# A change to a kernel

A Trainium2 kernel in raw Bass. Each change is traced through the code before it is run; then its result is given, and at the end why.

## The inputs

From the reference program:

~~~python
D_MODEL = 2048
BATCH = 1
SEQ = 256
DEPTH = 2
DEC_BATCH = 8
DEC_SEQ = 4
PAST_LEN = 1024
PAGE_SIZE = 128
D_A = D_MODEL // 2
A_GROUPS = 8
A_CHUNK = 128
B_HEADS = 8
B_HEAD_DIM = (D_MODEL // 2) // B_HEADS
D_B = B_HEADS * B_HEAD_DIM
MOBA_BLOCK = 256
MOBA_TOPK = 3
Q_BLOCK = 128
D_C = D_MODEL
CONV_W = 31
N_AB = (DEPTH + 1) // 2
N_CONV = DEPTH // 2
EPS = 1e-6
NEG = -1e30
kernel_name = 'hybrid_chunkmlp_moba_conformer_decode_step'
_drawn_inputs = setup_inputs
def setup_inputs(seed: int = 0) -> dict:
    key = jax.random.key(seed)
    ks = jax.random.split(key, 32)
    f = jnp.float32
    n_pages = PAST_LEN // PAGE_SIZE
    n_phys = (DEC_BATCH * n_pages * 5) // 4
    nrm = lambda k, s, sc: jax.random.normal(k, s, f) * sc
    d_ab_in = 3 * D_A + 4 * D_B
    perm = jax.random.permutation(ks[5], n_phys)[:DEC_BATCH * n_pages]
    return {
        'x_prompt': nrm(ks[0], (BATCH, SEQ, D_MODEL), 1.0),
        'x_sample': nrm(ks[1], (DEC_BATCH, DEC_SEQ, D_MODEL), 1.0),
        'cache_b_k': nrm(ks[2], (N_AB, n_phys, PAGE_SIZE, B_HEADS, B_HEAD_DIM), 1.0),
        'cache_b_v': nrm(ks[3], (N_AB, n_phys, PAGE_SIZE, B_HEADS, B_HEAD_DIM), 1.0),
        'state_c_conv': nrm(ks[4], (N_CONV, DEC_BATCH, CONV_W - 1, D_C), 0.5),
        'page_table': perm.reshape(DEC_BATCH, n_pages).astype(jnp.int32),
        'c_prompt': nrm(ks[6], (BATCH, D_MODEL), 1.0),
        'c_sample': nrm(ks[7], (DEC_BATCH, D_MODEL), 1.0),
        'ada_w': nrm(ks[8], (DEPTH, D_MODEL, 3 * D_MODEL), 0.5 * D_MODEL ** -0.5),
        'ada_b': nrm(ks[9], (DEPTH, 3 * D_MODEL), 0.01),
        'norm_g': 1.0 + nrm(ks[10], (DEPTH, D_MODEL), 0.05),
        'ab_w_in': nrm(ks[11], (N_AB, D_MODEL, d_ab_in), D_MODEL ** -0.5),
        'a_ln_g': 1.0 + nrm(ks[12], (N_AB, D_A), 0.05),
        'a_ln_b': nrm(ks[13], (N_AB, D_A), 0.05),
        'a_ws': nrm(ks[14], (N_AB, A_GROUPS, A_CHUNK, A_CHUNK), A_CHUNK ** -0.5),
        'a_bs': 1.0 + nrm(ks[15], (N_AB, A_GROUPS, A_CHUNK), 0.1),
        'ab_w_out': nrm(ks[16], (N_AB, D_A + D_B, D_MODEL), (D_A + D_B) ** -0.5),
        'c_w_in': nrm(ks[17], (N_CONV, D_MODEL, 3 * D_C), D_MODEL ** -0.5),
        'c_conv_w': nrm(ks[18], (N_CONV, CONV_W, D_C), CONV_W ** -0.5),
        'c_conv_b': nrm(ks[19], (N_CONV, D_C), 0.01),
        'c_ln_g': 1.0 + nrm(ks[20], (N_CONV, D_C), 0.05),
        'c_ln_b': nrm(ks[21], (N_CONV, D_C), 0.05),
        'c_w_out': nrm(ks[22], (N_CONV, D_C, D_MODEL), D_C ** -0.5),
        'final_norm_g': 1.0 + nrm(ks[23], (D_MODEL,), 0.05),
    }
def setup_inputs(seed=0):
    import zlib
    import numpy as np
    out = dict(_drawn_inputs(seed))
    spreads = {}
    factors = {'ada_b': 3.653, 'a_bs': 5.728, 'c_conv_b': 8.0, 'c_ln_g': 8.0, 'c_ln_b': 8.0}
    for name, (base, spread) in spreads.items():
        noise = np.random.default_rng([zlib.crc32(name.encode()), seed]).standard_normal(out[name].shape)
        drawn = base * np.exp(spread * noise) if base else spread * noise
        out[name] = __import__('jax').numpy.asarray(drawn.astype(out[name].dtype))
    for name, factor in factors.items():
        out[name] = (out[name] * factor).astype(out[name].dtype)
    return out
~~~

## The kernel

This version passes the check below. Parts that the changes do not touch are left out, as marked.

~~~python
from contextlib import ExitStack
import concourse.bass as bass
from concourse import mybir
F32 = mybir.dt.float32
F32R = mybir.dt.float32r
I32 = mybir.dt.int32
ACT = mybir.ActivationFunctionType
ALU = mybir.AluOpType
AX = mybir.AxisListType
P = 128
D = 2048
KC = D // P
SEQ = 256
NS, DS = 8, 4
SR0 = SEQ
R = SEQ + NS * DS
HEADS, HD = 8, 128
# ... lines 18 to 23 left out
CW = 31
HALO = CW - 1
NC9 = 1 + NS
EPS = 1e-6
# ... lines 28 to 30 left out
PAIRS_QKV, PAIRS_REST, PAIRS_OUT, PAIRS_AB, PAIRS_Z = 12, 16, 8, 16, 8
P_AB = PAIRS_QKV + PAIRS_REST + PAIRS_OUT
P_Z = P_AB + PAIRS_AB
P_OUT1 = P_Z + PAIRS_Z
NQKV = 4 * PAIRS_QKV
JO = NQKV + 16 + 16 - P_AB
X_AB, A_AB = 36, 20
TAPROWS = 72
EXPOS = HALO + DS
def trunk(nc, x_prompt, x_sample, cache_k, cache_v, state_conv, page_table, c_prompt, c_sample, ada_w, ada_b,
# ... lines 41 to 52 left out
    yp_v = y_prompt[0]
# ... lines 54 to 59 left out
    with ExitStack() as ctx:
        def sb(name, shape, dt=F32):
            return ctx.enter_context(nc.sbuf_tensor(name, shape, dt))
        def sem(name):
            return ctx.enter_context(nc.semaphore(name))
        XT = sb("XT", [P, KC, R])
        HH = sb("HH", [P, KC, R], F32R)
        HL = sb("HL", [P, KC, R], F32R)
# ... lines 68 to 74 left out
        ADA = sb("ADA", [P, 48, NC9])
        VT = sb("VT", [P, 208])
        IDENT = sb("IDENT", [P, P])
        ONES = sb("ONES", [P, P])
        SCR = sb("SCR", [P, 3 * R])
        CWT = sb("CWT", [P, KC, CW])
        RT = sb("RT", [P, 4])
        PS = ctx.enter_context(nc.psum_tensor("PS", [P, 8, 512], F32))
        ACC = [0, 1, 2, 3]
        M0, M1, M2, M3 = 4, 5, 6, 7
        RB = SCR[:, 0:R]
# ... lines 86 to 90 left out
        V_CB, V_CLNG, V_CLNB = VT[:, 48:64], VT[:, 64:80], VT[:, 80:96]
        V_FIN = VT[:, 96:112]
        V_ADAB = VT[:, 112:208]
        def A(lo, n, parts=P):
            return ACTS[0:parts, lo:lo + n]
        def chunks(first, n):
            return A(first * R, n * R).rearrange("p (c r) -> p c r", r=R)
        Q, K, V = chunks(0, 8), chunks(8, 8), chunks(16, 8)
# ... lines 99 to 113 left out
        HOFF = KC * (SEQ + HALO + NS * EXPOS)
        HF = A(HOFF, KC * R).rearrange("p (c r) -> p c r", r=R)
# ... lines 116 to 125 left out
        KT = A(6912, 4096).rearrange("p (b j h n) -> p b j h n", b=2, j=4, h=2)
# ... lines 127 to 136 left out
        WST = A(7936, 1024).rearrange("p (g t) -> p g t", g=GC)
        W4 = A(8960, 128)
        BSB = A(13824, 1024).rearrange("p (g t) -> p g t", g=GC)
        MIXS = SCR[:, R:R + 256].rearrange("p (g s t) -> p g s t", g=GC, s=NS)
        MIXT = SCR[:, R + 256:R + 512].rearrange("p (g s t) -> p g s t", g=GC, s=NS)
# ... lines 142 to 148 stand in the diff
        s_rows = [sem(f"rows_loaded{t}") for t in range(3)]
        s_cz = sem("crow_zeroed")
        s_vec = sem("vectors_loaded")
        s_ptab = sem("page_table_loaded")
        s_ident = sem("identity_built")
# ... lines 154 to 161 left out
        cl_rdy, ln_mean, ln_y, ln_r, ln_s, ln_z, f_cpa, f_cpd, s_fin = (sem(n) for n in (
# ... lines 163 to 167 left out
        acc_free = sem("acc_free")
        x_rdy = [sem(f"x_rdy{c}") for c in range(4)]
        x_used = [sem(f"x_used{c}") for c in range(4)]
        ada_cp, ada_tr, ada_done = sem("ada_copied"), sem("ada_turned"), sem("ada_done")
        s_sq, s_sqmm = sem("squares_ready"), sem("squares_summed")
        s_hf, s_hh, s_hl = sem("rows_normalised"), sem("input_hi"), sem("input_lo")
        s_act, s_dve, s_pool = sem("act_chain"), sem("dve_chain"), sem("pool_chain")
        s_stat, s_root = sem("statistic_ready"), sem("root_ready")
# ... lines 176 to 188 left out
        o_row, o_tr, o_cp = sem("o_row"), sem("o_turned"), sem("o_copied")
        g_ws, g_wst, g_wsc, g_act, g_vt, g_mix, g_bs = (sem("ws_masked"), sem("ws_turned"), sem("ws_copied"),
            sem("gate_acts"), sem("va_turned"), sem("mixed"), sem("bs_loaded"))
        st_ld, st_tr, st_cp = sem("state_loaded"), sem("state_turned"), sem("state_copied")
        s_ex, s_tap = sem("taps_spread"), sem("taps_done")
# ... lines 194 to 200 stand in the diff
        x_sq, x_diag, x_rb, s_sc = sem("x_row_squares"), sem("x_factors_spread"), sem("x_factors_summed"), sem("scale_ready")
        s_cw, s_cwt = sem("conv_weights_loaded"), sem("conv_weights_turned")
        s_xn = sem("x_times_factor")
        s_out = sem("outputs_stored")
        s_zero = sem("halo_zeroed")
# ... lines 206 to 211 left out
        def link(eng, who, ins):
            chain_n[who] += 1
            ins.then_inc(chain_sem[who], 1)
            eng.wait_ge(chain_sem[who], chain_n[who])
        def bc(ap, shape):
            return ap.to_broadcast(shape)
        def part(ap):
            return ap.rearrange("p c (s i) -> p c s i", i=DS)
        def store(eng, dst, src):
            eng.dma_start(dst, src).then_inc(s_out, 16)
# ... lines 222 to 236 left out
        def hi(act, i):
# ... lines 238 to 240 left out
            act.activation(WHI[:, i % 4], WRAW[:, i % 4], ACT.Copy).then_inc(w_hi, 1)
        def lo(eng, i):
            c = i % 4
            eng.wait_ge(w_hi, i + 1)
            eng.tensor_tensor(WLO[:, c], WRAW[:, c], WHI[:, c].bitcast(F32), ALU.subtract).then_inc(w_lo[c], 1)
# ... lines 246 to 255 left out
        def rest_part(pe, n, g, read=None):
            i, job, c, kk = 48 + n, 48 + n // 4, n % 4, g // 2
            if g == 0:
                if c == 0:
                    pe.wait_ge(acc_free, job - 1)
# ... lines 261 to 267 left out
        def out_chunk(pe, y):
            i, q, h = 112 + y, y // 2, y % 2
            if h == 0:
                pe.wait_ge(acc_free, 64 + q - 1)
            pe.wait_ge(w_lo[i % 4], i // 4 + 1)
            for kk in range(4):
                k = 8 * (q // 8) + 4 * h + kk
                pe.wait_ge(s_hl, KC + k + 1)
# ... lines 276 to 280 left out
                sp.wait_ge(w_lo[c], p)
                sp.dma_start(WRAW[:, c], w_v[:, 4 * c:4 * c + 4, col:col + 256]).then_inc(w_raw[c], 16)
        def split_hi4(act, p):
            for c in range(4):
                hi(act, 4 * p + c)
# ... lines 286 to 292 stand in the diff
                pe.wait_ge(s_hl, inputs + 4 * c + 4)
                for kk in range(4):
                    for n in range(2):
# ... lines 296 to 301 stand in the diff
            if x:
                sp.wait_ge(x_used[c], x)
            layer, col = (0, 512 * (a // 2 + 4 * (a % 2))) if a < 8 else (0, 512 * a) if a < 12 else (1, 512 * (a - 12))
            for half in range(2):
# ... lines 306 to 311 left out
        def ada_sum(pe, x, a, bank):
            if a:
                pe.wait_ge(ada_done, a)
            for c in range(4):
                pe.wait_ge(x_rdy[c], need(x + 1, c))
                for kk in range(4):
                    last = pe.matmul(PS[32 * kk:32 * kk + 32, bank, :], CT[:, 4 * c + kk, :],
                                     XR[:, c, kk * 512:(kk + 1) * 512], start=c == 0, stop=c == 3)
                last.then_inc(x_used[c], 1)
        def ada_copy(act, x, a, bank):
# ... lines 322 to 324 left out
            act.activation(ADAS, PS[:, bank, :], ACT.Copy).then_inc(ada_cp, 1)
        def ada_turn(pe, a):
            pe.wait_ge(ada_cp, a + 1)
            for m in range(4):
                last = pe.transpose(PS[:, M1, m * P:(m + 1) * P], ADAS[:, m * P:(m + 1) * P], IDENT[:])
            last.then_inc(ada_tr, 1)
        def ada_home(dve, a):
            b, layer = (a // 2 + 4 * (a % 2), 0) if a < 8 else (a, 0) if a < 12 else (a - 12, 1)
            dve.wait_ge(ada_tr, a + 1)
            dst = ADA[:, 4 * b:4 * b + 4, :]
            src = PS[:, M1, :].rearrange("p (m j r) -> p m r j", m=4, j=4)[:, :, 0:NC9, :]
            dve.tensor_reduce(dst, src, AX.X, ALU.add).then_inc(ada_part, 1)
            dve.wait_ge(ada_part, a + 1)
            bias = V_ADAB[:, 48 * layer + 4 * b:48 * layer + 4 * b + 4]
            dve.tensor_tensor(dst, dst, bc(bias.unsqueeze(2), [P, 4, NC9]), ALU.add).then_inc(ada_done, 1)
        def scale_times_gain(dve, layer):
            sc = ADA[:, 16:32, :]
            link(dve, "dve", dve.tensor_scalar(sc, sc, 1.0, None, ALU.add))
            link(dve, "dve", dve.tensor_tensor(sc, sc, bc(V_NORM[:, 16 * layer:16 * layer + 16].unsqueeze(2), [P, 16, NC9]), ALU.mult))
        def add_gated(dve, used, parity, n, seq):
# ... lines 345 to 351 left out
            for x in range(2):
                xt = XT[:, n + x, 0:SEQ]
# ... lines 354 to 356 left out
            dve.tensor_tensor(xs, acc, xs, ALU.add).then_inc(s_res, 1)
            dve.wait_ge(s_res, seq + 1)
            dve.sem_inc(acc_free, 1)
        def root(act, n):
            act.wait_ge(s_stat, n)
            act.activation(RB, RB, ACT.Sqrt).then_inc(s_root, 1)
        def lo_part(dve, src, k, dst, count):
            dve.wait_ge(s_hh, count + 1)
            dve.tensor_tensor(HL[:, dst, :], src[:, k, :], HH[:, dst, :].bitcast(F32), ALU.subtract).then_inc(s_hl, 1)
        def start_act(act):
# ... lines 367 to 369 left out
            act.dma_start(CROW[1:NC9, :], c_sample).then_inc(s_crow, 16)
# ... lines 371 to 373 left out
            for t, rows in ((norm_g.rearrange("l (k p) -> (l k) p", p=P), 32),
# ... lines 375 to 380 left out
                act.dma_start(VROWS1[at:at + rows, :], t).then_inc(s_vec, 16)
# ... lines 382 to 386 left out
            act.wait_ge(s_ident, 3)
# ... lines 388 to 412 left out
        def start_pe(pe):
# ... lines 414 to 424 left out
            pe.transpose(PS[:, M2, 112:208], VROWS2, IDENT[0:96, 0:96]).then_inc(s_setup_pe, 1)
# ... lines 426 to 432 left out
            pe.transpose(PS[:, M2, 0:P], ROWSEED, IDENT[:]).then_inc(s_setup_pe, 1)
# ... lines 434 to 440 left out
        def x_copy(dve, k):
            dve.wait_ge(xt_tr, k + 1)
            dve.tensor_copy(XT[:, k, :], PS[:, ACC[k % 4], 0:R]).then_inc(xt_cp, 1)
        def x_scaled(dve, kg):
            ks = slice(4 * kg, 4 * kg + 4)
            dve.tensor_tensor(HF[:, ks, :], XT[:, ks, :], bc(RB.unsqueeze(1), [P, 4, R]), ALU.mult).then_inc(s_xn, 1)
        def start_dve(dve):
# ... lines 448 to 450 left out
            dve.tensor_copy(CT[:], PS[:, M3, :].rearrange("p (k c) -> p k c", c=32)).then_inc(s_setup_cp, 1)
            dve.wait_ge(s_setup_pe, 2)
            dve.tensor_copy(VT[:], PS[:, M2, 0:208]).then_inc(s_setup_cp, 1)
            dve.wait_ge(x_sq, 3)
            link(dve, "dve", dve.tensor_scalar(RT[:, 0:3], RT[:, 0:3], 1.0 / D, EPS, ALU.mult, ALU.add))
            dve.reciprocal(RT[:, 0:3], RT[:, 0:3]).then_inc(s_stat, 1)
            for k in range(4, KC):
                x_copy(dve, k)
            dve.wait_ge(s_root, 1)
# ... lines 460 to 481 left out
        def own_mask(dve):
            dve.wait_ge(s_consts, 2)
            for b in range(2):
                link(dve, "dve", dve.tensor_scalar(OTMP[:, b, :], IOTA4, QROW, None, ALU.is_le))
            link(dve, "dve", dve.tensor_tensor(OTMP, OTMP, OMASK, ALU.mult))
            link(dve, "dve", dve.tensor_scalar(OTMP, OTMP, -NEG, NEG, ALU.mult, ALU.add))
            for n in range(NBLK):
                dve.tensor_scalar(SLOFF[:, n:n + 1], SLROW, float(BLOCK * n), None, ALU.mult)
            for b in range(2):
                last = dve.scalar_tensor_tensor(OMASK[:, b, :], IOTA4, SLROW, OTMP[:, b, :], ALU.mult, ALU.add)
            last.then_inc(s_setup_cp, 1)
        def scale4(dve, kg):
            ks = slice(4 * kg, 4 * kg + 4)
            sc = ADA[:, 16 + 4 * kg:20 + 4 * kg, :]
            dve.wait_ge(ada_done, 2 * kg + 2)
            link(dve, "dve", dve.tensor_scalar(sc, sc, 1.0, None, ALU.add))
            dve.tensor_tensor(sc, sc, bc(V_NORM[:, ks].unsqueeze(2), [P, 4, NC9]), ALU.mult).then_inc(s_sc, 1)
            dve.wait_ge(s_sc, kg + 1)
            dve.wait_ge(s_xn, kg + 1)
            hs = part(HF[:, ks, SR0:R])
            link(dve, "dve", dve.tensor_tensor(hs, hs, bc(sc[:, :, 1:NC9].unsqueeze(3), [P, 4, NS, DS]), ALU.mult))
            dve.tensor_tensor(hs, hs, bc(ADA[:, ks, 1:NC9].unsqueeze(3), [P, 4, NS, DS]), ALU.add).then_inc(s_hf, 1)
        def modulate4(act, kg):
            act.wait_ge(s_sc, kg + 1)
            act.wait_ge(s_xn, kg + 1)
            for k in range(4 * kg, 4 * kg + 4):
                link(act, "act", act.activation(HF[:, k, 0:SEQ], HF[:, k, 0:SEQ], ACT.Identity,
                                                bias=ADA[:, k, 0:1], scale=ADA[:, 16 + k, 0:1]))
                act.wait_ge(s_hf, kg + 1)
                act.activation(HH[:, k, :], HF[:, k, :], ACT.Copy).then_inc(s_hh, 1)
        def start_pool(pool):
            pool.memset(CROW, 0.0).then_inc(s_cz, 1)
            link(pool, "pool", pool.memset(IDENT[:], 0.0))
# ... lines 515 to 521 stand in the diff
                      allow_small_or_imprecise_dtypes=True)
            for h in range(HEADS):
                last = pool.memset(seed[32:33, :, h, :], SLOPES[h])
            link(pool, "pool", last)
            pool.sem_inc(s_consts, 1)
            pool.iota(IOTA4, [[0, NS], [1, DS]], base=0, channel_multiplier=0, allow_small_or_imprecise_dtypes=True)
            link(pool, "pool", pool.memset(OMASK, 0.0))
# ... lines 529 to 532 left out
            link(pool, "pool", last)
            pool.sem_inc(s_consts, 1)
            pool.wait_ge(s_hl, KC)
            pool.iota(PMASK[:, 0:P], [[1, P]], base=0, channel_multiplier=-1, allow_small_or_imprecise_dtypes=True)
            link(pool, "pool", pool.iota(PMASK[:, P:384], [[1, 2 * P]], base=-P, channel_multiplier=-1,
# ... lines 538 to 542 left out
        PART_SETS = [ACC[0:2], ACC[2:4], [M2, M3]]
# ... lines 544 to 547 left out
        def part_products(pe, i):
            kg, j = i // PAIRS_QKV, i % PAIRS_QKV
            if i >= 3:
                pe.wait_ge(acc_free, i - 2 if i < NQKV - PAIRS_QKV + 2 else i - 1)
            pe.wait_ge(w_lo[i % 4], i // 4 + 1)
            for kk in range(4):
                if j == 0:
                    pe.wait_ge(s_hl, 4 * kg + kk + 1)
# ... lines 556 to 558 left out
        def part_out(dve, i):
            kg, j = i // PAIRS_QKV, i % PAIRS_QKV
            dve.wait_ge(w_used, i + 1)
            dst = A(2 * j * R, 2 * R).rearrange("p (c r) -> p c r", r=R)
            src = PS[:, part_set(i)[0]:part_set(i)[0] + 2, 0:R]
            if kg == 0:
                dve.tensor_copy(dst, src).then_inc(acc_free, 1)
            else:
                if j < 2:
                    dve.wait_ge(acc_free, PAIRS_QKV * kg)
                dve.tensor_tensor(dst, src, dst, ALU.add).then_inc(acc_free, 1)
        def qkv_pe(pe):
            for i in range(NQKV):
# ... lines 572 to 576 left out
                if i == 4:
                    pe.wait_ge(s_cw, 16)
                    pe.wait_ge(acc_free, 3)
# ... lines 580 to 583 left out
                if i >= 45:
                    pe.wait_ge(acc_free, 44)
# ... lines 586 to 596 left out
        def qkv_dve(dve):
            for i in range(NQKV):
# ... lines 599 to 601 left out
                if i == 3:
                    dve.wait_ge(s_cwt, 1)
                    dve.tensor_copy(CWT[:], PS[:, M3, 0:KC * CW].rearrange("p (w k) -> p k w", k=KC)).then_inc(s_setup_cp, 1)
# ... lines 605 to 617 left out
        FILLS = [(K, 2, 0), (K, 2, 1), (K, 0, 0), (K, 0, 1), (K, 1, 0), (K, 1, 1),
                 (V, 0, 0), (V, 1, 0), (V, 2, 0), (V, 0, 1), (V, 1, 1), (V, 2, 1)]
        FILL_ROWS = [KROW[2], KROW[2], KROW[0], KROW[0], KROW[1], KROW[1],
                     VROW[0], VROW[1], VNEW, VROW[0], VROW[1], VNEW]
        def row_fill(pe, f):
            t, rt, half = FILLS[f]
            rows = P if rt < 2 else NS * DS
# ... lines 625 to 630 left out
        def row_copy(eng, f):
            t, rt, half = FILLS[f]
            rows = P if rt < 2 else NS * DS
            dst = FILL_ROWS[f][:, half * 512:(half + 1) * 512]
# ... lines 635 to 830 left out
        def k_save(eng, u, c, g4):
# ... lines 832 to 835 left out
            dst = KT[:, hh % 2, j].rearrange("p h n -> p (h n)")
# ... lines 837 to 1051 left out
        def o_place(dve, b):
            dve.wait_ge(o_tr, b + 1)
            dve.wait_ge(zt_use, 4)
            for h in range(HEADS):
                src = PS[:, M2 + h // 4, (h % 4) * P:(h % 4 + 1) * P].rearrange("p (j g q) -> p j g q", j=4, g=HEADS)[:, :, h, :]
                dst = Q[:, h, SR0 + 16 * b:SR0 + 16 * b + 16].rearrange("p (j q) -> p j q", j=4)
# ... lines 1058 to 1165 left out
        def mix_samples(dve):
# ... lines 1167 to 1169 left out
            for s in range(DS):
                n = DS - s
                w = W4.rearrange("p (g t s) -> p g t s", g=GC, t=DS)[:, :, s:, s].unsqueeze(2)
                dst = MIXS if s == 0 else MIXT
# ... lines 1174 to 1187 left out
        def v_dve(dve):
            for m in range(32):
# ... lines 1190 to 1223 left out
                if m == 18:
                    dve.wait_ge(g_vt, 5)
                    dve.wait_ge(g_mix, 2)
                    dve.tensor_copy(AVROW[:, 512:1024], PS[0:NS * DS, M1, :]).then_inc(g_av, 1)
# ... lines 1228 to 1236 left out
        def gmlp_pool(pool):
            pool.wait_ge(ks_head, 16)
            pool.dma_start(WSROW, a_ws[0].rearrange("g t s -> t g s")).then_inc(g_wld, 16)
            for g in range(GC):
                pool.dma_start(W4[:, 16 * g:16 * g + 16].rearrange("p (t s) -> p t s", s=DS),
                               a_ws[0, g, 0:DS, 0:DS].unsqueeze(0).to_broadcast([P, DS, DS])).then_inc(g_w4, 16)
# ... lines 1243 to 1249 left out
        SQ2 = [A(13536 + 2 * R * x, 2 * R).rearrange("p (c r) -> p c r", r=R) for x in range(3)]
        S2 = A(13536 + 6 * R, 2 * R).rearrange("p (c r) -> p c r", r=R)
        OUT_SUM = {1: 16, 4: 17, 7: 18, 10: 19}
        def pair_square(act, x):
            act.wait_ge(s_res, 8 + x + 1)
            if x >= 3:
                act.wait_ge(n1_add, x - 2)
            act.activation(SQ2[x % 3], XT[:, 2 * x:2 * x + 2, :], ACT.Square).then_inc(n1_sq, 1)
        def pair_add(dve, x):
            dve.wait_ge(n1_sq, x + 1)
            if x == 0:
                dve.tensor_copy(S2, SQ2[0]).then_inc(n1_add, 1)
            else:
                dve.wait_ge(n1_add, x)
                dve.tensor_tensor(S2, S2, SQ2[x % 3], ALU.add).then_inc(n1_add, 1)
# ... lines 1265 to 1278 left out
        def out0_act(act):
# ... lines 1280 to 1282 left out
            for q in range(16):
# ... lines 1284 to 1289 left out
                if q in (2, 3):
                    for k in range(4 * (q - 2), 4 * (q - 2) + 4):
                        act.activation(HH[:, GC + k, :], Q[:, k, :], ACT.Copy).then_inc(s_hh, 1)
# ... lines 1293 to 1296 left out
                if q >= 10:
                    pair_square(act, q - 10)
        def out0_dve(dve):
            times_za(dve, 3)
            for k in range(4, GC):
                lo_part(dve, VA, k, k, KC + k)
            o_scale(dve, 1)
            for q in range(16):
# ... lines 1305 to 1309 left out
                    add_gated(dve, 112 + 2 * q, (q - 1) % 2, 2 * ((q - 1) % 8), q - 1)
                if q < 14:
                    lo(dve, 116 + 2 * q)
                if 3 <= q < 7:
                    for k in (2 * (q - 3), 2 * (q - 3) + 1):
# ... lines 1315 to 1333 stand in the diff
            if f == 0:
                pe.wait_ge(st_ld, 32)
                pe.wait_ge(o_cp, 2)
            if f >= 2:
# ... lines 1338 to 1344 stand in the diff
            act.wait_ge(st_tr, f + 1)
            dst = GLU[:, 4 * g:4 * g + 4, SEQ + HALO:GP].rearrange("p c (s o) -> p c s o", o=EXPOS)
            act.activation(dst[:, :, 4 * t:4 * t + 4, 0:HALO],
# ... lines 1348 to 1396 stand in the diff
        def sigmoid_b(act, d):
            p = P_AB + 2 * d
            act.wait_ge(w_used, 4 * p + 4)
            act.wait_ge(acc_free, JO + p)
            act.activation(SIG[:, 2 * d:2 * d + 2, :], PS[:, 0:2, 0:R], ACT.Sigmoid).then_inc(acc_free, 1)
        def glu(dve, d):
            p, m = P_AB + 2 * d + 1, 2 * d
            dve.wait_ge(w_used, 4 * p + 4)
            dve.wait_ge(acc_free, JO + p)
            dve.tensor_tensor(GLU[:, m:m + 2, HALO:HALO + SEQ], PS[:, 2:4, 0:SEQ], SIG[:, m:m + 2, 0:SEQ], ALU.mult)
            dst = GLU[:, m:m + 2, SEQ + HALO:GP].rearrange("p c (s o) -> p c s o", o=EXPOS)[:, :, :, HALO:EXPOS]
            dve.tensor_tensor(dst, part(PS[:, 2:4, SR0:R]), part(SIG[:, m:m + 2, SR0:R]), ALU.mult).then_inc(acc_free, 1)
        def spread(act, m, piece):
            lo, hi = (0, 17) if piece == 0 else (17, EXPOS)
            if piece == 0:
                act.wait_ge(acc_free, JO + P_AB + 2 * (m // 2) + 2)
# ... lines 1413 to 1415 left out
            g = GLU[:, m, :]
            gp = g[:, lo:]
            src = bass.AP(tensor=gp.tensor, offset=gp.offset, ap=[gp.ap[0], [1, hi - lo], [4, 64]])
            act.activation(EX[:, lo:hi, 0:64], src, ACT.Copy)
            srcs = g[:, SEQ + HALO:GP].rearrange("p (s o) -> p o s", o=EXPOS)[:, lo:hi, :]
            act.activation(EX[:, lo:hi, 64:TAPROWS], srcs, ACT.Copy).then_inc(s_ex, 1)
        def taps(dve, m, w0, w1):
            n0 = TAPN * m
            for w in range(w0, w1):
                src = EX[:, w:w + DS, :].rearrange("p o l -> p (o l)")
                tap = CWT[:, m, w:w + 1]
                dst = PSA if w % 2 == 0 else PSB
# ... lines 1428 to 1433 left out
                if w == 0:
                    ins = dve.tensor_scalar(dst, src, tap, V_CB[:, m:m + 1], ALU.mult, ALU.add)
                elif w == 1:
                    ins = dve.tensor_scalar(dst, src, tap, None, ALU.mult)
                elif w == CW - 1:
                    ins = dve.scalar_tensor_tensor(Y[:, m, :], src, tap, dst, ALU.mult, ALU.add)
                else:
                    ins = dve.scalar_tensor_tensor(dst, src, tap, dst, ALU.mult, ALU.add)
                ins.then_inc(s_tap, 1)
            if w1 == CW:
                dve.wait_ge(s_tap, n0 + CW)
                dve.tensor_tensor(Y[:, m, :], PSB, Y[:, m, :], ALU.add).then_inc(s_tap, 1)
        def ab_pe(pe):
# ... lines 1447 to 1455 stand in the diff
            for d in range(8):
                p, m = P_AB + 2 * d, 2 * (d - 1)
                if d:
                    spread(act, m, 0)
# ... lines 1460 to 1467 left out
                if d % 2 == 0:
                    ada_copy(act, X_AB + d // 2, A_AB + d // 2, M0)
# ... lines 1470 to 1472 left out
        def ab_dve(dve):
            for d in range(8):
# ... lines 1475 to 1477 left out
                elif d:
# ... lines 1479 to 1481 left out
                if d % 2:
                    ada_home(dve, A_AB + d // 2)
# ... lines 1484 to 1501 left out
        def z_pe(pe):
            for z in range(8):
                products(pe, P_Z + z, z % 2, 2 * KC)
                if z == 0:
                    pe.wait_ge(ada_done, A_AB + 4)
# ... lines 1507 to 1520 left out
        def z_act(act):
            for z in range(8):
# ... lines 1523 to 1526 left out
                for c in range(4):
# ... lines 1528 to 1530 left out
                    if z == 6:
                        for k in range(4 * c, 4 * c + 4):
                            act.wait_ge(ln_r, c + 1)
                            act.activation(Y[:, k, :], Y[:, k, :], ACT.Silu, bias=V_CLNB[:, k:k + 1],
                                           scale=V_CLNG[:, k:k + 1]).then_inc(ln_s, 1)
# ... lines 1536 to 1538 left out
                act.wait_ge(acc_free, JO + p)
                act.activation(Z[:, 2 * z:2 * z + 2, :], PS[:, 2 * (z % 2):2 * (z % 2) + 2, 0:R], ACT.Silu).then_inc(acc_free, 1)
                if z == 0:
                    spread(act, 15, 1)
                if z == 3:
# ... lines 1544 to 1546 left out
                    for q in range(4):
                        act.wait_ge(ln_y, q + 1)
                        act.activation(SQY[:, 4 * q:4 * q + 4, :], Y[:, 4 * q:4 * q + 4, :], ACT.Square).then_inc(ln_sq, 1)
# ... lines 1550 to 1554 left out
        def gated_hi(act, c):
            act.wait_ge(w_used, 4 * (P_OUT1 - 1) + c + 1)
            for k in range(4 * c, 4 * c + 4):
                act.wait_ge(ln_z, k + 1)
                act.activation(HH[:, k, :], YN[:, k, :], ACT.Copy).then_inc(s_hh, 1)
        def tail_copy(act, f):
            act.wait_ge(cp_tr, f + 1)
            act.activation(CPROW[:, 512 * f:512 * f + 512], PS[0:62, (M2, M3)[f % 2], :], ACT.Copy).then_inc(cp_cp, 1)
        def z_dve(dve):
# ... lines 1564 to 1567 left out
            link(dve, "dve", dve.tensor_scalar(RB, PS[:, M0, 0:R], 1.0 / D, None, ALU.mult))
            for q in range(4):
                y = Y[:, 4 * q:4 * q + 4, :]
                dve.tensor_tensor(y, y, bc(RB.unsqueeze(1), [P, 4, R]), ALU.subtract).then_inc(ln_y, 1)
            dve.wait_ge(ln_sum, 1)
            link(dve, "dve", dve.tensor_scalar(RB, PS[:, M1, 0:R], 1.0 / D, EPS, ALU.mult, ALU.add))
            dve.reciprocal(RB, RB).then_inc(s_stat, 1)
            dve.wait_ge(s_root, 4)
            for q in range(4):
                y = Y[:, 4 * q:4 * q + 4, :]
                dve.tensor_tensor(y, y, bc(RB.unsqueeze(1), [P, 4, R]), ALU.mult).then_inc(ln_r, 1)
            for k in range(KC):
                if k == 14:
                    for x in range(12):
                        lo_part(dve, YN, x, x, 3 * KC + x)
                dve.wait_ge(ln_s, k + 1)
                dve.wait_ge(acc_free, JO + P_Z + k // 2 + 1)
# ... lines 1585 to 1587 left out
            for k in range(12, KC):
                lo_part(dve, YN, k, k, 3 * KC + k)
        def cln_pool(pool):
            pool.wait_ge(acc_free, JO + P_Z)
            pool.tensor_copy(CL[:, :, 0:HALO], GLU[:, :, SEQ:SEQ + HALO])
            src = GLU[:, :, SEQ + HALO:GP].rearrange("p c (s o) -> p c s o", o=EXPOS)[:, :, :, HALO:EXPOS]
# ... lines 1594 to 1600 stand in the diff
            pe.wait_ge(f_row, 4 * g + 4)
            if 2 <= f < 9:
                pe.wait_ge((f_cpa, f_cpd)[f % 2], f // 2)
            for x in range(4):
                last = pe.transpose(PS[0:rows, FB[f], x * P:(x + 1) * P], YF[:, 4 * g + x, rt * P:rt * P + rows], IDENT[:])
            last.then_inc(f_tr, 1)
# ... lines 1607 to 1631 stand in the diff
            dve.wait_ge(n2_sq, x + 1)
            if x == 0:
                dve.tensor_copy(SF, PS[:, M2:M3 + 1, 0:R]).then_inc(n2_add, 1)
            else:
                dve.wait_ge(n2_add, x)
                dve.tensor_tensor(SF, PS[:, M2:M3 + 1, 0:R], SF, ALU.add).then_inc(n2_add, 1)
        def row_view(f):
            g, rt = f // 3, f % 3
            rows = P if rt < 2 else NS * DS
            return YROW[rt][:, 512 * g:512 * g + 512], PS[0:rows, FB[f], :], rows, rt
        def out1_act(act):
            for x in range(8):
# ... lines 1644 to 1662 stand in the diff
        def row_copy_out(act, f):
            act.wait_ge(f_tr, f + 1)
            dst, src, rows, rt = row_view(f)
            act.activation(dst, src, ACT.Copy).then_inc(f_cpa, 1)
        def row_copy_dve(dve, f):
            dve.wait_ge(f_tr, f + 1)
            dst, src, rows, rt = row_view(f)
            dve.tensor_copy(dst, src).then_inc(f_cpd, 1)
        def out1_dve(dve):
            for x in range(8):
# ... lines 1673 to 1697 stand in the diff
            pool.wait_ge(cp_cp, 4)
            store(pool, conv_prompt[0, 0], CPROW[0:HALO])
            for s in range(NS):
                store(pool, conv_sample[0, s, HALO - DS:HALO, :], CPROW[HALO + DS * s:HALO + DS * s + DS])
        @block.sync
        def _(sp):
# ... lines 1704 to 1747 left out
            for s in range(16):
                d = s // 2
                load_pair(sp, P_AB + s, cin_v, 256 * d + D * (1 - s % 2))
                if s in (3, 7, 11):
                    load_ada4(sp, X_AB + s // 4 + 1, A_AB + s // 4 + 1)
            for i in range(8):
                load_pair(sp, P_Z + i, cin_v, 2 * D + 256 * i)
# ... lines 1755 to 1766 stand in the diff
            qkv_pe(pe)
            prompt_pe(pe)
            k_pe(pe)
            v_pe(pe)
            out0_pe(pe)
# ... lines 1772 to 1835 left out
~~~

## The check

Each version is built for the chip and then run in the instruction-level simulator with its race detector on. The run must end, and the outputs must be finite and agree with the reference within bounds. A version can fail by a data race, a semaphore race, a deadlock, NaN or inf, wrong values, a read of memory that it has not written, or a refusal by the build. The simulator fills memory that was never written with NaN and refuses most reads of bytes that still belong to an earlier tile.

## Change 1, to the kernel above

~~~diff
--- before.py
+++ after.py
@@ -142,7 +142,7 @@
         GP = SEQ + HALO + NS * EXPOS
         GLU = A(0, KC * GP).rearrange("p (c n) -> p c n", n=GP)
         Y = HF
-        STROW = [A(HOFF, D, 120), A(HOFF + D, D, 120)]
+        STROW = [GLU[0:120, :, HALO + P * t:HALO + P * t + P] for t in range(2)]
         EX = A(HOFF + KC * R, EXPOS * TAPROWS).rearrange("p (o l) -> p o l", l=TAPROWS)
         Z = XR[:].rearrange("p a n -> p (a n)")[:, 0:KC * R].rearrange("p (c r) -> p c r", r=R)
         YROW = [A(HOFF, D), A(HOFF + D, D), A(HOFF + 2 * D, D, 32)]
@@ -194,7 +194,8 @@
         ln_sq, ln_sum = sem("cln_squares"), sem("cln_squares_summed")
         cp_tr, cp_cp = sem("conv_rows_turned"), sem("conv_rows_copied")
         f_tr, f_row = sem("final_turned"), sem("final_scaled")
-        n1_sq, n1_add, n1_sum, n1_mod = sem("x1_squares"), sem("x1_squares_added"), sem("x1_squares_summed"), sem("x1_modulated")
+        n1_sq, n1_add, n1_sum, n1_mod = sem("x1_squares"), sem("x1_squares_added"), sem("x1_squares_summed"), sem("x1_scaled")
+        n1_last, n2_last = sem("x1_last_squares"), sem("x2_last_squares")
         n2_sq, n2_add, n2_sum = sem("x2_squares"), sem("x2_squares_added"), sem("x2_squares_summed")
         f_end0, f_end1 = sem("y_by_dve"), sem("y_by_act")
         xt_tr, xt_cp, acc_part = sem("x_turned"), sem("x_copied"), sem("partial_sums_taken")
@@ -286,7 +287,7 @@
         def split_lo4(eng, p):
             for c in range(4):
                 lo(eng, 4 * p + c)
-        def products(pe, p, parity, inputs):
+        def products(pe, p, parity, inputs, turn=None):
             pe.wait_ge(acc_free, JO + p - 1)
             for c in range(4):
                 pe.wait_ge(w_lo[c], p + 1)
@@ -296,6 +297,8 @@
                         last = product(pe, 4 * p + c, kk, n, 4 * c + kk, ACC[2 * parity:2 * parity + 2],
                                        c == 0 and kk == 0, c == 3 and kk == 3)
                 last.then_inc(w_used, 1)
+                if c == 1 and turn is not None:
+                    final_turn(pe, turn)
         def need(x, c):
             return 32 * min(x, 16) + 64 * max(0, min(x, 32) - 16) + 32 * max(0, x - 32)
         def load_ada(sp, x, a, c):
@@ -515,7 +518,8 @@
             pool.affine_select(out=IDENT[:], in_=IDENT[:], compare_op=ALU.not_equal, fill=1.0, base=0,
                                pattern=[[-1, P]], channel_multiplier=1).then_inc(s_ident, 1)
             pool.memset(ONES[:], 1.0).then_inc(s_ident, 1)
-            pool.memset(RT[:], 1.0).then_inc(s_ident, 1)
+            pool.memset(RT[:, 3:4], EPS)
+            pool.memset(RT[:, 0:3], 1.0).then_inc(s_ident, 1)
             link(pool, "pool", pool.memset(ROWSEED, 0.0))
             seed = ROWSEED.rearrange("p (j h q) -> p j h q", j=4, h=HEADS)
             pool.iota(ROWSEED[0:1, :], [[0, 4], [0, HEADS], [1, DS]], base=0, channel_multiplier=0,
@@ -1315,19 +1319,34 @@
                         lo_part(dve, Q, k, GC + k, KC + GC + k)
                 if q - 2 in OUT_SUM:
                     ada_home(dve, OUT_SUM[q - 2])
-                if q == 14:
-                    scale_times_gain(dve, 1)
                 if q >= 11:
                     pair_add(dve, q - 11)
+                if q == 12:
+                    dve.wait_ge(ada_done, 20)
+                    scale_times_gain(dve, 1)
+                    sh = ADA[:, 0:16, 1:NC9]
+                    link(dve, "dve", dve.tensor_tensor(sh, sh, bc(ADA[:, 0:16, 0:1], [P, 16, NS]), ALU.subtract))
+                    for x in range(3):
+                        pair_scaled(dve, x)
+                if q > 12:
+                    pair_scaled(dve, q - 10)
+            pair_add(dve, 5)
+            pair_scaled(dve, 6)
             add_gated(dve, 144, 1, 14, 15)
-            for x in range(5, 8):
-                pair_add(dve, x)
+            xt = XT[:, 14:16, :]
+            dve.tensor_tensor(SQ2[7 % 3], xt, xt, ALU.mult).then_inc(n1_last, 1)
+            pair_scaled(dve, 7)
+        def pair_scaled(dve, x):
+            for k in (2 * x, 2 * x + 1):
+                dve.tensor_scalar(HF[:, k, 0:SEQ], XT[:, k, 0:SEQ], ADA[:, 16 + k, 0:1], None, ALU.mult)
+            dve.tensor_tensor(part(HF[:, 2 * x:2 * x + 2, SR0:R]), part(XT[:, 2 * x:2 * x + 2, SR0:R]),
+                              bc(ADA[:, 16 + 2 * x:18 + 2 * x, 1:NC9].unsqueeze(3), [P, 2, NS, DS]), ALU.mult).then_inc(n1_mod, 1)
         def state_pool(pool):
             pool.wait_ge(s_hl, 2 * KC)
             pool.wait_ge(g_avst, 16)
             pool.memset(GLU[:, :, 0:HALO], 0.0).then_inc(s_zero, 1)
             for t in range(2):
-                pool.dma_start(STROW[t], state_conv[0, 4 * t:4 * t + 4].rearrange("s w d -> (s w) d")).then_inc(st_ld, 16)
+                pool.dma_start(STROW[t], state_conv[0, 4 * t:4 * t + 4].rearrange("s w (k c) -> (s w) k c", c=P)).then_inc(st_ld, 16)
             store(pool, conv_sample[0, :, 0:HALO - DS, :], state_conv[0, :, DS:HALO, :])
         def state_turn(pe, f):
             t, g = f // 4, f % 4
@@ -1338,7 +1357,7 @@
                 pe.wait_ge(st_cp, f - 1)
             for x in range(4):
                 last = pe.transpose(PS[:, (M2, M3)[f % 2], x * 120:(x + 1) * 120],
-                                    STROW[t][:, (4 * g + x) * P:(4 * g + x + 1) * P], IDENT[0:120, 0:120])
+                                    STROW[t][:, 4 * g + x, :], IDENT[0:120, 0:120])
             last.then_inc(st_tr, 1)
         def state_copy(act, f):
             t, g = f // 4, f % 4
@@ -1348,49 +1367,55 @@
                            PS[:, (M2, M3)[f % 2], 0:480].rearrange("p (c s w) -> p c s w", c=4, w=HALO),
                            ACT.Copy).then_inc(st_cp, 1)
         def norm1_pe(pe):
-            pe.wait_ge(n1_add, 8)
+            pe.wait_ge(n1_add, 6)
             pe.wait_ge(st_cp, 8)
             for x in range(2):
-                last = pe.matmul(PS[:, M3, 0:R], ONES[:], S2[:, x, :], start=x == 0, stop=x == 1)
+                pe.matmul(PS[:, M3, 0:R], ONES[:], S2[:, x, :], start=x == 0, stop=False)
+            pe.wait_ge(n1_sq, 7)
+            for x in range(2):
+                pe.matmul(PS[:, M3, 0:R], ONES[:], SQ2[6 % 3][:, x, :], start=False, stop=False)
+            pe.wait_ge(n1_last, 1)
+            for x in range(2):
+                last = pe.matmul(PS[:, M3, 0:R], ONES[:], SQ2[7 % 3][:, x, :], start=False, stop=x == 1)
             last.then_inc(n1_sum, 1)
+            ada_sum(pe, X_AB, A_AB, M0)
         def norm1_act(act):
             pair_square(act, 6)
-            pair_square(act, 7)
-            act.activation(RT[:, 3:4], RT[:, 3:4], ACT.Sqrt)
+            act.activation(RT[:, 2:3], RT[:, 3:4], ACT.Sqrt)
             hi(act, 4 * P_AB + 3)
-            root(act, 3)
+            act.wait_ge(n1_sum, 1)
+            act.activation(RB, PS[:, M3, 0:R], ACT.Sqrt, bias=RT[:, 3:4], scale=1.0 / D).then_inc(s_root, 1)
             act.wait_ge(w_used, 4 * P_AB)
             for k in range(KC):
-                if k % 2 == 0:
-                    act.wait_ge(s_hf, 4 + k // 4 + 1)
-                    link(act, "act", act.activation(HF[:, k, 0:SEQ], HF[:, k, 0:SEQ], ACT.Identity,
-                                                    bias=ADA[:, k, 0:1], scale=ADA[:, 16 + k, 0:1]))
-                else:
-                    act.wait_ge(n1_mod, k // 2 + 1)
-                act.activation(HH[:, k, :], HF[:, k, :], ACT.Copy).then_inc(s_hh, 1)
+                act.wait_ge(s_hf, 4 + (k + 1 if k < 4 else k // 4 + 4))
+                act.activation(HH[:, k, :], HF[:, k, :], ACT.Identity, bias=ADA[:, k, 0:1]).then_inc(s_hh, 1)
         def norm1_dve(dve):
-            dve.wait_ge(n1_sum, 1)
-            link(dve, "dve", dve.tensor_scalar(RB, PS[:, M3, 0:R], 1.0 / D, EPS, ALU.mult, ALU.add))
-            dve.reciprocal(RB, RB).then_inc(s_stat, 1)
-            dve.wait_ge(st_tr, 8)
+            rb = PS[:, M2, 0:R]
             dve.wait_ge(s_root, 3)
-            for q in range(5):
-                if q < 4:
-                    ks = slice(4 * q, 4 * q + 4)
-                    hs = part(HF[:, ks, SR0:R])
-                    link(dve, "dve", dve.tensor_tensor(HF[:, ks, SR0:R], XT[:, ks, SR0:R],
-                                                       bc(RB[:, SR0:R].unsqueeze(1), [P, 4, NS * DS]), ALU.mult))
-                    link(dve, "dve", dve.tensor_tensor(hs, hs, bc(ADA[:, 16 + 4 * q:20 + 4 * q, 1:NC9].unsqueeze(3), [P, 4, NS, DS]), ALU.mult))
-                    link(dve, "dve", dve.tensor_tensor(hs, hs, bc(ADA[:, 4 * q:4 * q + 4, 1:NC9].unsqueeze(3), [P, 4, NS, DS]), ALU.add))
-                    dve.tensor_tensor(HF[:, ks, 0:SEQ], XT[:, ks, 0:SEQ], bc(RB[:, 0:SEQ].unsqueeze(1), [P, 4, SEQ]),
-                                      ALU.mult).then_inc(s_hf, 1)
-                    dve.wait_ge(s_hf, 4 + q + 1)
-                    for k in (4 * q + 1, 4 * q + 3):
-                        dve.tensor_scalar(HF[:, k, 0:SEQ], HF[:, k, 0:SEQ], ADA[:, 16 + k, 0:1], ADA[:, k, 0:1],
-                                          ALU.mult, ALU.add).then_inc(n1_mod, 1)
-                if q:
-                    for k in range(4 * q - 4, 4 * q):
-                        lo_part(dve, HF, k, k, 2 * KC + k)
+            dve.reciprocal(rb, RB).then_inc(s_stat, 1)
+            dve.wait_ge(s_stat, 3)
+            def samples(q):
+                hs = HF[:, 4 * q:4 * q + 4, SR0:R]
+                link(dve, "dve", dve.tensor_tensor(hs, hs, bc(rb[:, SR0:R].unsqueeze(1), [P, 4, NS * DS]), ALU.mult))
+                return dve.tensor_tensor(part(hs), part(hs), bc(ADA[:, 4 * q:4 * q + 4, 1:NC9].unsqueeze(3), [P, 4, NS, DS]), ALU.add)
+            def prompt(k, n):
+                hp = HF[:, k:k + n, 0:SEQ]
+                dve.tensor_tensor(hp, hp, bc(rb[:, 0:SEQ].unsqueeze(1), [P, n, SEQ]), ALU.mult).then_inc(s_hf, 1)
+            def low(k):
+                dve.wait_ge(s_hh, 2 * KC + k + 1)
+                dve.scalar_tensor_tensor(HL[:, k, :], HF[:, k, :], ADA[:, k, 0:1], HH[:, k, :].bitcast(F32),
+                                         ALU.add, ALU.subtract).then_inc(s_hl, 1)
+            samples(0)
+            for k in range(4):
+                prompt(k, 1)
+                if k:
+                    low(k - 1)
+            low(3)
+            for q in range(1, 4):
+                samples(q)
+                prompt(4 * q, 4)
+                for k in range(4 * q, 4 * q + 4):
+                    low(k)
         SIG = Y
         TAPN = CW + 1
         PSA, PSB = PS[:, M2, 0:R], PS[:, M3, 0:R]
@@ -1447,9 +1472,9 @@
             for d in range(8):
                 p = P_AB + 2 * d
                 products(pe, p, 0, 2 * KC)
-                if d % 2 == 0:
+                if d in (2, 4, 6):
                     ada_sum(pe, X_AB + d // 2, A_AB + d // 2, M0)
-                else:
+                elif d % 2:
                     ada_turn(pe, A_AB + d // 2)
                 products(pe, p + 1, 1, 2 * KC)
         def ab_act(act):
@@ -1594,7 +1619,9 @@
             pool.tensor_copy(CL[:, :, HALO:62].rearrange("p c (s i) -> p c s i", i=DS), src).then_inc(cl_rdy, 1)
         YF = chunks(0, KC)
         SF = SCR[:, R:3 * R].rearrange("p (c r) -> p c r", r=R)
-        TURNS = [(), (), (), (0, 1), (2,), (3, 4), (5,), (6, 7)]
+        TURNS = [(), (), (0, 1), (2,), (3, 4), (5,), (6, 7), ()]
+        SQ7 = [A(4608, 2 * R).rearrange("p (c r) -> p c r", r=R), A(4608 + 2 * R, 2 * R).rearrange("p (c r) -> p c r", r=R)]
+        RBANK = [ACC[0], M2, M3]
         def final_turn(pe, f):
             g, rt = f // 3, f % 3
             rows = P if rt < 2 else NS * DS
@@ -1607,25 +1634,34 @@
         FB = [(M0, M1)[f % 2] for f in range(9)] + ACC[1:]
         def out1_pe(pe):
             for x in range(8):
-                products(pe, P_OUT1 + x, x % 2, 3 * KC)
+                products(pe, P_OUT1 + x, x % 2, 3 * KC, 8 if x == 7 else None)
                 for f in TURNS[x]:
                     final_turn(pe, f)
-            final_turn(pe, 8)
+            pe.wait_ge(n2_add, 6)
+            pe.wait_ge(acc_free, JO + P_OUT1 + 7)
+            row_sums(pe, SF, True, False)
+            pe.wait_ge(n2_sq, 7)
+            row_sums(pe, SQ7[0], False, False)
+            pe.wait_ge(n2_last, 1)
+            row_sums(pe, SQ7[1], False, True).then_inc(n2_sum, 1)
             pe.wait_ge(acc_free, JO + P_OUT1 + 8)
             for f in range(9, 12):
                 final_turn(pe, f)
-            pe.wait_ge(n2_add, 8)
+        def row_sums(pe, sq, start, stop):
             for rt in range(3):
                 rows = P if rt < 2 else NS * DS
                 for x in range(2):
-                    last = pe.matmul(PS[0:rows, ACC[0], rt:rt + 1], SF[:, x, rt * P:rt * P + rows], ONES[:, 0:1],
-                                     start=x == 0, stop=x == 1)
-            last.then_inc(n2_sum, 1)
+                    last = pe.matmul(PS[0:rows, RBANK[rt], 0:1], sq[:, x, rt * P:rt * P + rows], ONES[:, 0:1],
+                                     start=start and x == 0, stop=stop and x == 1)
+            return last
         def last_square(act, x):
             act.wait_ge(s_res, 16 + x + 1)
-            if x:
-                act.wait_ge(n2_add, x)
-            act.activation(PS[:, M2:M3 + 1, 0:R], XT[:, 2 * x:2 * x + 2, :], ACT.Square).then_inc(n2_sq, 1)
+            if x < 6:
+                if x:
+                    act.wait_ge(n2_add, x)
+                act.activation(PS[:, M2:M3 + 1, 0:R], XT[:, 2 * x:2 * x + 2, :], ACT.Square).then_inc(n2_sq, 1)
+            elif x == 6:
+                act.activation(SQ7[0], XT[:, 2 * x:2 * x + 2, :], ACT.Square).then_inc(n2_sq, 1)
             for k in (2 * x, 2 * x + 1):
                 act.activation(YF[:, k, :], XT[:, k, :], ACT.Identity, scale=V_FIN[:, k:k + 1]).then_inc(f_row, 1)
         def last_add(dve, x):
@@ -1644,19 +1680,18 @@
                 for f in TURNS[x - 1] if x else ():
                     if f % 2 == 0:
                         row_copy_out(act, f)
+                if x:
+                    last_square(act, x - 1)
                 if x < 7:
                     split_hi4(act, P_OUT1 + x + 1)
-                if x:
-                    last_square(act, x - 1)
+            act.activation(SCR[:, 0:1], RT[:, 3:4], ACT.Sqrt)
+            row_copy_out(act, 8)
             last_square(act, 7)
-            act.activation(RT[:, 3:4], RT[:, 3:4], ACT.Sqrt)
-            for f in (6, 8):
-                row_copy_out(act, f)
             act.wait_ge(s_stat, 5)
             act.activation(RT[:, 0:3], RT[:, 0:3], ACT.Sqrt).then_inc(s_root, 1)
             act.wait_ge(s_root, 5)
             act.wait_ge(f_cpd, 4)
-            act.activation(YROW[1][:, 0:1536], YROW[1][:, 0:1536], ACT.Identity, scale=RT[:, 1:2])
+            act.activation(YROW[1][:, 0:1536], YROW[1][:, 0:1536], ACT.Identity, scale=RT[:, 1:2]).then_inc(f_end1, 1)
             act.wait_ge(f_tr, 11)
             dst, src, rows, rt = row_view(10)
             act.activation(dst, src, ACT.Identity, scale=RT[0:rows, rt:rt + 1]).then_inc(f_end1, 1)
@@ -1673,25 +1708,31 @@
                 for f in TURNS[x - 1] if x else ():
                     if f % 2:
                         row_copy_dve(dve, f)
+                if x == 7:
+                    dve.memset(RT[:, 0:3], 1.0)
                 add_gated(dve, 4 * (P_OUT1 + x) + 4, x % 2, 2 * x, 16 + x)
-                if x:
+                if 0 < x < 7:
                     last_add(dve, x - 1)
-            dve.memset(RT[:, 0:3], 1.0)
-            last_add(dve, 7)
-            row_copy_dve(dve, 7)
+            xt = XT[:, 14:16, :]
+            dve.tensor_tensor(SQ7[1], xt, xt, ALU.mult).then_inc(n2_last, 1)
             dve.wait_ge(n2_sum, 1)
-            dve.tensor_scalar(RT[:, 0:2], PS[:, ACC[0], 0:2], 1.0 / D, EPS, ALU.mult, ALU.add)
-            link(dve, "dve", dve.tensor_scalar(RT[0:NS * DS, 2:3], PS[0:NS * DS, ACC[0], 2:3], 1.0 / D, EPS, ALU.mult, ALU.add))
+            for rt in range(3):
+                rows = P if rt < 2 else NS * DS
+                last = dve.tensor_scalar(RT[0:rows, rt:rt + 1], PS[0:rows, RBANK[rt], 0:1], 1.0 / D, EPS, ALU.mult, ALU.add)
+            link(dve, "dve", last)
             dve.reciprocal(RT[:, 0:3], RT[:, 0:3]).then_inc(s_stat, 1)
             dve.wait_ge(s_root, 5)
             dve.wait_ge(f_cpa, 5)
+            dve.wait_ge(f_cpd, 4)
+            for n in range(2):
+                y = YROW[0][:, 768 * n:768 * n + 768]
+                dve.tensor_scalar(y, y, RT[:, 0:1], None, ALU.mult).then_inc(f_end0, 1)
             dve.wait_ge(f_tr, 12)
-            dve.wait_ge(f_cpd, 4)
-            for rt in (0, 2):
-                rows = P if rt < 2 else NS * DS
-                dve.tensor_scalar(YROW[rt][:, 0:1536], YROW[rt][:, 0:1536], RT[0:rows, rt:rt + 1], None, ALU.mult)
-                dst, src, rows, rt = row_view(9 + rt)
-                dve.tensor_scalar(dst, src, RT[0:rows, rt:rt + 1], None, ALU.mult).then_inc(f_end0, 1)
+            dst, src, rows, rt = row_view(9)
+            dve.tensor_scalar(dst, src, RT[:, 0:1], None, ALU.mult).then_inc(f_end0, 1)
+            dve.tensor_scalar(YROW[2][:, 0:1536], YROW[2][:, 0:1536], RT[0:NS * DS, 2:3], None, ALU.mult)
+            dst, src, rows, rt = row_view(11)
+            dve.tensor_scalar(dst, src, RT[0:rows, 2:3], None, ALU.mult).then_inc(f_end0, 1)
         def out1_pool(pool):
             for i in range(1, 8):
                 split_lo4(pool, P_OUT1 + i)
@@ -1755,12 +1796,18 @@
             for i in range(8):
                 load_pair(sp, P_OUT1 + i, cout_v, 256 * i)
             sp.wait_ge(f_end0, 1)
-            sp.dma_start(yp_v[0:P], YROW[0]).then_inc(s_fin, 16)
+            sp.dma_start(yp_v[0:P, 0:768], YROW[0][:, 0:768]).then_inc(s_fin, 16)
+            sp.wait_ge(f_end0, 2)
+            sp.dma_start(yp_v[0:P, 768:1536], YROW[0][:, 768:1536]).then_inc(s_fin, 16)
             sp.wait_ge(f_end1, 1)
-            sp.dma_start(yp_v[P:2 * P], YROW[1]).then_inc(s_fin, 16)
-            sp.wait_ge(f_end0, 2)
+            sp.dma_start(yp_v[P:2 * P, 0:1536], YROW[1][:, 0:1536]).then_inc(s_fin, 16)
+            sp.wait_ge(f_end0, 3)
+            sp.dma_start(yp_v[0:P, 1536:D], YROW[0][:, 1536:D]).then_inc(s_fin, 16)
+            sp.wait_ge(f_end1, 2)
+            sp.dma_start(yp_v[P:2 * P, 1536:D], YROW[1][:, 1536:D]).then_inc(s_fin, 16)
+            sp.wait_ge(f_end0, 4)
             sp.dma_start(ys_v, YROW[2]).then_inc(s_fin, 16)
-            sp.wait_ge(s_fin, 48)
+            sp.wait_ge(s_fin, 6 * 16)
         @block.tensor
         def _(pe):
             start_pe(pe)
~~~

### Trace

1. Diff in order.
- `STROW` moves from `A(HOFF..)` into `GLU[0:120, :, 30:158]` and `[.., 158:286]`.
- New semaphores `n1_last`, `n2_last`.
- `products` gains `turn`.
- `RT[:, 3:4]` is set to EPS.
- `out0_dve`: scale work moves to q == 12, the sample shift becomes a difference, and `pair_scaled` writes HF.
- State DMA and transposes are reshaped.
- Norm 1: the sum is split over S2, SQ2[0] and SQ2[1]; Sqrt reads PSUM M3; the reciprocal goes to M2; modulation is reordered.
- `ada_sum` of `X_AB` moves ahead of the first `ab` products.
- Final phase: new `TURNS`, `SQ7`, `RBANK`, `row_sums`, and six output DMAs.

2. Does the new STROW overlap other GLU bytes? GP = 256 + 30 + 8*34 = 558. STROW[0] holds columns 30 to 157 and STROW[1] 158 to 285. The halo memset takes 0 to 29 and `state_copy` starts at 286, so the byte sets are disjoint. The DMA source "(s w) k c" is [120, 16, 128], equal to the destination. The transpose reads [120, 128] with `IDENT[0:120, 0:120]`.

3. Who used GLU's bytes before, and who writes them next? Q, K and V lie at 0..6911. The DMA sits behind `pool.wait_ge(s_hl, 2 * KC)`, so all `lo_part` reads of VA and Q are complete, and behind `g_avst`. The next writer of columns 30..285 is `glu`, after `w_used` of P_AB products, which PE issues after `norm1_pe` waits `st_cp` 8. Every STROW read precedes that.

4. HF is now written at q == 12, without the DVE waiting on `g_avst` or `st_tr`. STROW no longer lies there. HF spans 8928..13535; W4 at 8960 is consumed by the DVE much earlier. AVROW's address and the q at which PE turns the state are left out, so an overlap with its store cannot be judged.

5. Trips of `out0_dve`.
- q = 12: `add_gated` seq 11 has finished pair 3; `ada_home(19)` makes `ada_done` 20; pairs 0, 1, 2 are scaled.
- q = 13: seq 12 finishes pair 4; pair 3 is scaled.
- q = 15: seq 14 finishes pair 6; pair 5 is scaled.
- After the loop: pair 6, then seq 15, then pair 7.
Each pair is final before its scaling. ADA blocks 0..31 come from a = 12..19, all present by q = 12. The gates, 32..47, are not touched by the moved work.

6. Square sums. `pair_add` runs for x = 0..4 in the loop and 5 after, so `n1_add` ends at 6. SQ2[0] is rewritten for x = 6 after `n1_add` 4, which is pair 3's read. SQ2[1] is rewritten by the DVE after pair 4's add, which pair 5's `wait_ge(n1_add, 5)` completed. PE waits 6, then `n1_sq` 7, then `n1_last`: all eight pairs are counted once. One start in M3 and one stop: a single legal group.

7. Is pair 7's HF write complete when `norm1_dve` reads it? `n1_last` is raised before `pair_scaled(7)`, so the `s_root` chain does not cover it. The later `reciprocal(rb, RB)` raises `s_stat`, and `dve.wait_ge(s_stat, 3)` waits for it. The Trainium skill's vector page calls the VectorE queue strict FIFO, with one intervening op removing the stale read. That wait covers pair 7.

8. Arithmetic of norm 1. RB = sqrt(sum/D + EPS), rb = 1/RB in M2. Samples: x*scale*rb + (shift_s - shift_p), then ACT adds `ADA[:, k, 0:1]` over all columns, giving shift_s. Prompt columns get shift_p. `low` computes (HF + shift_p) - HH, matching HH's argument. Operand rules: one PSUM input for each DVE multiply, and fp32 writes to PSUM, both legal under the Trainium skill's PSUM page.

9. Counts. `s_hf` enters at 4; `prompt` for k = 0..3 gives 5..8, then groups give 9, 10, 11. ACT waits 4+k+1 for k < 4, and for k = 4, 8, 12 waits 9, 10, 11. `s_hh` and `s_hl` still take 16 increments each. M2 is free, because `s_root` 3 follows `n1_sum`, which follows `st_cp` 8.

10. Does EPS survive until ACT uses it as bias? The printed warm-up now writes `RT[:, 2:3]`. Other writes of column 3, if any, would stand in left-out lines. The memset of column 3 precedes the incremented memset of columns 0..2 on Pool; both touch the same partitions, so each core serves them in order.

11. Can the early `ada_sum(X_AB)` hang? It needs `ada_done` 20, reached at q = 12, and x = 36 loaded. SP's loop starts with x = 37 after P_AB+3, so 36 is loaded earlier in left-out lines. M0's earlier copy is implied by `ada_done` 20. ACT's matching copy stays at d = 0.

12. Final turns.
- PE x = 2 turns 0 and 1, needing `f_row` 4: ACT's `last_square(1)` at x = 2, before its next split.
- x = 4: turn 4 needs `f_cpa` 2, copies 0 and 2, made at ACT x = 3 and x = 4.
- x = 6: turns 6 and 7 need `f_row` 12 (`last_square(5)`, ACT x = 6), `f_cpa` 3 and `f_cpd` 3 (copy 5 at DVE x = 6, before `add_gated`).
- Inside x = 7, turn 8 needs `f_cpa` 4, copy 6 at the start of ACT x = 7.
No wait points backward.

13. Row sums. `n2_add` reaches 6 at DVE x = 6; M2 and M3 are then unread. `acc_free` JO+P_OUT1+7 means pair 6 has left ACC[0]. x = 6 squares go to SQ7[0] (`n2_sq` 7), x = 7 to SQ7[1] (`n2_last`). The three groups sit in three banks, so interleaving them clears nobody's bits. Turns 9..11 use ACC[1:], disjoint from RBANK. SQ7 at 4608..5759 begins just past YF; CPROW's and YN's addresses are left out.

14. RT and outputs. The DVE memset at x = 7 touches columns 0..2, while the ACT warm-up reads column 3 and writes `SCR[:, 0:1]`, RB's dead bytes since `ln_r`. SF starts at R. `f_end0` goes 1, 2 (halves of YROW[0], f = 0, 3, 6), 3 (f = 9), 4 (YROW[2] with f = 11). `f_end1` goes 1, 2. SP waits exactly these, and six DMAs give `s_fin` 96. The slices 0:768, 768:1536 and 1536:2048 cover the rows.

15. Weighing. No printed line yields a fault. The residual risks are hidden addresses (AVROW, CPROW) and a hidden write to RT column 3. The riskiest new access is `norm1_dve`'s read of pair 7 in HF, closed by `dve.wait_ge(s_stat, 3)`. The forecast is that the version passes.

Verdict before the run: it passes the check (chance of passing: 77 in 100).

### Result

The version passed the check. It also gave the right result on a Trainium2 chip.

## Why change 1 passed

A near version failed with a data race:

~~~text
RaceCondition: Single-core race (core 0)
READ(ADA) without proper synchronization with prior op WRITE(ADA) which is DVE instruction #642, but this READ is only synchronized with DVE instructions through #641.
Prior Instruction I-16117 : DVE TensorTensor wait:S[ada_reduced]>=20 out=[dt.float32@ADA_set+252:[[432, 128], [1, 36]]] in=[dt.float32@ADA_set+252:[[432, 128], [1, 36]], dt.float32@VT_set+188:[[208, 128], [1, 4], [0, 9]]] op=AluOpType.add  update:S[ada_done]++1
[cut]
~~~

From that version to this one:

~~~diff
--- before.py
+++ after.py
@@ -1323,7 +1323,8 @@
                     pair_add(dve, q - 11)
                 if q == 12:
+                    dve.wait_ge(ada_done, 20)
                     scale_times_gain(dve, 1)
                     sh = ADA[:, 0:16, 1:NC9]
-                    dve.tensor_tensor(sh, sh, bc(ADA[:, 0:16, 0:1], [P, 16, NS]), ALU.subtract)
+                    link(dve, "dve", dve.tensor_tensor(sh, sh, bc(ADA[:, 0:16, 0:1], [P, 16, NS]), ALU.subtract))
                     for x in range(3):
                         pair_scaled(dve, x)
~~~

The change moves `scale_times_gain(dve, 1)` from q == 14 to q == 12. In that trip `q - 2` is 10, so `ada_home(dve, 19)` has just been issued, with only `pair_add(dve, 1)` between. `ada_home` writes ADA in two steps; its last add covers blocks 28 to 31, since b = 7. The scale reads `ADA[:, 16:32, :]`, which includes them. The line `dve.wait_ge(ada_done, 20)` makes the scale wait for that add.

The near version lacked that wait. Its message names the prior write as `DVE TensorTensor` with `ada_reduced` >= 20, output `ADA_set+252` (28 * 9) and update `ada_done`: the last add of `ada_home(19)`. The read was synchronised only through DVE #641, one short of #642. The part of the message shown does not print the reader; it is likely the first `tensor_scalar` of `scale_times_gain`. The added `link` is not tied to this message.

The rule comes from the message. The Trainium skill's vector page agrees that queue order does not make a same-engine read-after-write safe. In the earlier kernel the scale stood two trips later, and the `dve.wait_ge(s_res, seq + 1)` in `add_gated` at q = 13 came after that write and before the scale.

The trace in hindsight. The forecast was right. Step 5 came closest to the deciding place: it ran q = 12 and said that "`ada_home(19)` makes `ada_done` 20", but never quoted or tested `dve.wait_ge(ada_done, 20)`, the line whose absence failed the near version. Step 15 named another access, pair 7 of HF, as the riskiest. The wording strict FIFO, which step 7 cites, stands on the Trainium skill's tensor and PSUM pages; the step's conclusion holds. Steps 4, 10, 11 and 13 rested on left-out lines: the addresses of AVROW, CPROW and YN, other writes of RT column 3, and the load of x = 36. The pass shows no fault in the simulator from them. The right result on the chip is also reported.

To carry over. When a read-modify-write is moved earlier on the Vector queue, find the last write of each byte it reads and check that a wait or an explicit drain that covers that write stands between them, such as a semaphore wait on that write's own increment, or on the increment of a later compute instruction of the same queue; queue order is not enough.
